# A change to a kernel

A Trainium2 kernel in raw Bass. Each change is traced through the code before it is run; then its result is given, and at the end why.

## The inputs

From the reference program:

~~~python
D_MODEL = 1024
BATCH = 1
SEQ = 1024
DEPTH = 1
DEC_BATCH = 1
DEC_SEQ = 32
PAST_LEN = 128
CHUNK = 64
D_POOL = 512
N_POOL_GROUPS = 4
POOL_GROUP = D_POOL // N_POOL_GROUPS
POOL_WINDOWS = (2, 4, 8, 16)
POOL_HIST = max(POOL_WINDOWS) - 1
D_CONV = 512
CONV_WIDTH = 31
CONV_HIST = CONV_WIDTH - 1
N_EXPERT_GROUPS = 4
EXPERTS_PER_GROUP = 8
TOP_K_INNER = 2
D_EXPERT = 256
IN_COLS = D_POOL + 2 * D_CONV + 2 * D_MODEL
RMS_EPS = 1e-6
LN_EPS = 1e-5
kernel_name = "gated_pool_conformer_hiermoe_stream"
_drawn_inputs = setup_inputs
def setup_inputs(seed: int = 0) -> dict:
    key = jax.random.key(seed)
    ks = jax.random.split(key, 24)
    n = lambda k, s, sc: jax.random.normal(k, s, jnp.float32) * sc
    G, E, F = N_EXPERT_GROUPS, EXPERTS_PER_GROUP, D_EXPERT
    return {
        'x_prompt': n(ks[0], (BATCH, SEQ, D_MODEL), 1.0),
        'x_sample': n(ks[1], (DEC_BATCH, DEC_SEQ, D_MODEL), 1.0),
        'state_pool': n(ks[2], (DEPTH, DEC_BATCH, POOL_HIST, D_POOL), 1.0),
        'state_conv': n(ks[3], (DEPTH, DEC_BATCH, CONV_HIST, D_CONV), 0.5),
        'g_mix': 1.0 + n(ks[4], (DEPTH, D_MODEL), 0.05),
        'w_in': n(ks[5], (DEPTH, D_MODEL, IN_COLS), D_MODEL ** -0.5),
        'w_pool_grp': n(ks[6], (DEPTH, N_POOL_GROUPS, POOL_GROUP, POOL_GROUP), POOL_GROUP ** -0.5),
        'pool_scale': 1.0 + n(ks[7], (DEPTH, D_POOL), 0.1),
        'w_pool_out': n(ks[8], (DEPTH, D_POOL, D_MODEL), D_POOL ** -0.5),
        'w_dw': n(ks[9], (DEPTH, CONV_WIDTH, D_CONV), CONV_WIDTH ** -0.5),
        'b_dw': n(ks[10], (DEPTH, D_CONV), 0.02),
        'ln_g': 1.0 + n(ks[11], (DEPTH, D_CONV), 0.05),
        'ln_b': n(ks[12], (DEPTH, D_CONV), 0.02),
        'w_conv_out': n(ks[13], (DEPTH, D_CONV, D_MODEL), D_CONV ** -0.5),
        'w_out': n(ks[14], (DEPTH, D_MODEL, D_MODEL), D_MODEL ** -0.5),
        'g_ffn': 1.0 + n(ks[15], (DEPTH, D_MODEL), 0.05),
        'w_rg': n(ks[16], (DEPTH, D_MODEL, G), D_MODEL ** -0.5),
        'b_rg': n(ks[17], (DEPTH, G), 0.01),
        'w_re': n(ks[18], (DEPTH, D_MODEL, G * E), D_MODEL ** -0.5),
        'b_re': n(ks[19], (DEPTH, G * E), 0.01),
        'w_gate': n(ks[20], (DEPTH, G, E, D_MODEL, F), D_MODEL ** -0.5),
        'w_up': n(ks[21], (DEPTH, G, E, D_MODEL, F), D_MODEL ** -0.5),
        'w_down': n(ks[22], (DEPTH, G, E, F, D_MODEL), F ** -0.5),
        'g_final': 1.0 + n(ks[23], (D_MODEL,), 0.05),
    }
def setup_inputs(seed=0):
    import zlib
    import numpy as np
    out = dict(_drawn_inputs(seed))
    spreads = {}
    factors = {'ln_b': 4.574, 'b_re': 3.455, 'b_rg': 5.94}
    for name, (base, spread) in spreads.items():
        noise = np.random.default_rng([zlib.crc32(name.encode()), seed]).standard_normal(out[name].shape)
        drawn = base * np.exp(spread * noise) if base else spread * noise
        out[name] = __import__('jax').numpy.asarray(drawn.astype(out[name].dtype))
    for name, factor in factors.items():
        out[name] = (out[name] * factor).astype(out[name].dtype)
    return out
~~~

## The kernel

This version passes the check below. Parts that the changes do not touch are left out, as marked.

~~~python
from contextlib import ExitStack
import concourse.bass as bass
from concourse import mybir
ACT = mybir.ActivationFunctionType
ALU = mybir.AluOpType
AX = mybir.AxisListType
F32 = mybir.dt.float32
F32R = mybir.dt.float32r
BF16 = mybir.dt.bfloat16
U32 = mybir.dt.uint32
I32 = mybir.dt.int32
P = 128
D = 1024
KD = D // P
# ... lines 15 to 17 left out
T = SEQ + DEC
TILES = (T + P - 1) // P
LAST = T - (TILES - 1) * P
XS, XN = 4, 3
CH = T // 3
CHUNKS = 3
D_POOL = 512
D_CONV = 512
GR = D_POOL // P
PH = 15
CW = 31
HIST = CW - 1
UW = PH + SEQ + PH + DEC
VW = HIST + SEQ + HIST + DEC
CWID = SEQ + HIST + DEC
G = 4
E = 8
GE = G * E
F = 256
KF = F // P
NR = G + GE
CAP = 104
# ... lines 40 to 47 stand in the diff
EARLY = 6
BATCHES = ((0, EARLY), (EARLY, TILES))
WIDE = max(b - a for a, b in BATCHES)
RMS_EPS = 1e-6
LN_EPS = 1e-5
def build(nc, I, O):
    with ExitStack() as ctx:
        def sem(name):
            return ctx.enter_context(nc.semaphore(name))
        cursor = [16512]
        def region(nbytes):
            o = cursor[0]
            cursor[0] += (nbytes + 31) // 32 * 32
            assert cursor[0] <= 229344, cursor
            return o
        def at(name, shape, dt, offset):
            return nc.alloc_sbuf_tensor_at(name, shape, dt, offset=offset)
        def small(name, shape, dt=F32):
            n = 4
            for s in shape[1:]:
                n *= s
            return at(name, shape, dt, region(n))
# ... lines 70 to 73 left out
        r_yp = region(2 * GR * T * 4)
        r_w = region(6 * KD * P * 4)
# ... lines 76 to 86 left out
        xs = at("xs", [P, XS, D], F32, r_yp)
        xn = at("xn", [P, XN, D], F32, r_yp + XS * D * 4)
        g_mix_b = at("g_mix_b", [P, D], F32, r_yp + (XS + XN) * D * 4)
# ... lines 90 to 92 left out
        W_AT = [(r_w + s * 4096, r_w + 12288 + s * 4096) for s in range(3)] + [(r_x, r_s + 4096)]
        w_raw = [at(f"w_raw{s}", [P, KD, P], F32, a) for s, (a, b) in enumerate(W_AT)]
        w_lo = [at(f"w_lo{s}", [P, KD, P], F32R, a) for s, (a, b) in enumerate(W_AT)]
        w_hi = [at(f"w_hi{s}", [P, KD, P], F32R, b) for s, (a, b) in enumerate(W_AT)]
# ... lines 97 to 104 left out
        assert 2 * UW * 4 <= 8704 and r_win + 8704 + T * 4 <= r_x
        d_hi = at("d_hi", [P, GR, T], F32R, r_yp)
        d_lo = at("d_lo", [P, GR, T], F32R, r_yp + GR * T * 4)
        y_hi = at("y_hi", [P, GR, T], F32R, r_yp)
        y_lo = at("y_lo", [P, GR, T], F32R, r_yp + GR * T * 4)
# ... lines 110 to 119 left out
        assert 24 * LN_W <= 2 * T * 4
        xr = at("xr", [P, 2, 512], F32, r_s)
        WO_AT = [[r_yp + q * 2 * T * 4 for q in range(4)], [r_uv + q * 8192 for q in range(4)]]
        wo_raw = [[at(f"wo_raw{h}{q}", [P, 2, 512], F32, o) for q, o in enumerate(WO_AT[h])] for h in range(2)]
        wo_lo = [[at(f"wo_lo{h}{q}", [P, 2, 512], F32R, o) for q, o in enumerate(WO_AT[h])] for h in range(2)]
        wo_hi = [[at(f"wo_hi{h}{q}", [P, 2, 512], F32R, o + 4096) for q, o in enumerate(WO_AT[h])] for h in range(2)]
        Gc = [at(f"Gc{j}", [P, T], F32, r_yp + (2 + j) * T * 4) for j in range(6)] + [S[:, 0, :], S[:, 1, :]]
# ... lines 127 to 137 left out
        h2 = at("h2", [P, 2, D], F32, r_w)
        h2T = at("h2T", [P, 2, KD, P], F32, r_w + 8192)
        g_ffn_b = at("g_ffn_b", [P, D], F32, r_w + 16384)
        w_r = at("w_r", [P, KD, NR], F32, r_w + 20480)
        b_r = at("b_r", [P, NR], F32, r_w + 21632)
        L = at("L", [P, TILES, NR], F32, r_w + 21792)
# ... lines 144 to 167 left out
        assert cur[0] <= r_wo + 4096
# ... lines 169 to 173 left out
        assert cur[0] <= r_s + 8448
        tg = const("tg", [P, WIDE, G], start=r_w + 23104)
# ... lines 176 to 178 left out
        te = const("te", [P, WIDE, E])
        oe = [const("oe0", [P, WIDE, E]), const("oe1", [P, WIDE, E])]
        oes = const("oes", [P, WIDE, E])
        g_col = const("g_col", [P, KD])
        assert cur[0] <= r_w + 24576
        Ek = const("Ek", [P, 2, TILES, GE], start=r_yp + 28320)
        A = const("A", [P, TILES, GE], BF16)
        tmp = const("tmp", [P, 2, WIDE, GE])
        assert cur[0] <= r_yp + 32768
        slot_f = const("slot_f", [P, CAP], start=r_yp + 32768)
        rank = const("rank", [P, 2, TILES])
        gmax = const("gmax", N9)
        dg = const("dg", [P, TILES, G])
        zsum = const("zsum", N9)
        ex = const("ex", N9)
        den = const("den", N9)
        ge8 = const("ge8", [P, PASSES - 1])
        assert cur[0] <= r_yp + 33792
        slot_rows = const("slot_rows", [P, 2, TILES, 2, GE], BF16, start=r_uv + 32768)
        assert cur[0] <= r_yp
        w_off = [r_yp, r_h, r_h + 24576, r_uv]
        wgu = [at(f"wgu{u}", [P, 2, KD, F], F32, w_off[u]) for u in range(WB)]
# ... lines 201 to 213 stand in the diff
        AT_hi = at("AT_hi", [P, KF, P], F32R, r_w + 2048)
        AT_lo = at("AT_lo", [P, KF, P], F32R, r_w + 3072)
        end_AT = [at("end_AT_hi", [P, KF, P], F32R, r_h + 57344), at("end_AT_lo", [P, KF, P], F32R, r_h + 58368)]
        wdn_hi = [at("wdn_hi0", [P, D], F32R, r_w + 20480), at("wdn_hi1", [P, D], F32R, r_w + 12288)]
        end_hi = [at(f"end_hi{c}", [P, D], F32R, r_h + 49152 + c * 4096) for c in range(KF)]
        wdn_lo = [at(f"wdn_lo{u}", [P, KF, D], F32R, w_off[u] + 16384) for u in range(WB)]
        yy = at("yy", [P, TILES, 2, D], F32, r_uv)
        assert r_uv + TILES * 2 * D * 4 <= r_w + 24576
        wts = const("wts", [P, TILES, 2], start=r_h + 65536)
        g_idx = const("g_idx", [P, GE])
        wrap = const("wrap", [P, GE])
        found = const("found", [P, GE])
        s_idx = const("s_idx", [P, GE])
        g_now = const("g_now", [P, 4], U32)
        s_now = const("s_now", [P, WB], U32)
        np_i = const("np_i", [P, 1], I32)
        assert cur[0] <= r_m
        g_fin_b = at("g_fin_b", [P, D], F32, r_h + 61440)
        sq3 = at("sq3", [P, 2, D], F32, r_s)
        half_sums = at("half_sums", [P, 2], F32, r_s + 8192)
        w_diag = at("w_diag", [P, len(SUMMED), 2, P], F32, r_h + 57344)
        end_diag = at("end_diag", [P, 2, P], F32, r_h + 53248)
        H2 = nc.dram_tensor("H2", (T, D), F32, kind="Internal").ap()
        YK = nc.dram_tensor("YK", (2 * T, D), F32, kind="Internal").ap()
        ps = ctx.enter_context(nc.psum_tensor("ps", [P, 8, 512], F32))
# ... lines 239 to 325 left out
        s_xtA = sem("s_xtA")
        s_xtD = sem("s_xtD")
# ... lines 328 to 331 left out
        s_dnhi = sem("s_dnhi")
# ... lines 333 to 351 left out
        s_gh = sem("s_gh")
# ... lines 353 to 359 left out
        xp = I["x_prompt"][0]
        block = ctx.enter_context(nc.Block())
        def x_rows(t):
            return (xp[t * P:(t + 1) * P, :], P) if t < TILES - 1 else (I["x_sample"][0], LAST)
        def wait(eng, s, v):
            if not isinstance(v, int) or v > 0:
                eng.wait_ge(s, v)
        def groups(eng, step, p):
            for i in range(2):
                for u in range(WB):
                    step(p, i, u)
            with eng.Fori(2, GE // WB - 1) as i:
                for u in range(WB):
                    step(p, i, u)
            for u in range(WB):
                step(p, GE // WB - 1, u)
        def rounds(eng, one):
            one(0)
            eng.wait_ge(s_np, 1)
            n = eng.value_load(np_i[0:1, 0:1], min_val=1, max_val=PASSES)
            with eng.If(n > 1):
# ... lines 381 to 386 stand in the diff
            return isinstance(i, int) and i == GE // WB - 1 and u >= WB - 2
        def runs(c, hist):
            a, b = c * CH, (c + 1) * CH
            out = []
            if a < SEQ:
                e = min(b, SEQ)
                out.append((0, hist + a, e - a))
            if b > SEQ:
                s = max(a, SEQ)
                out.append((s - a, 2 * hist + s, b - s))
            return out
        def turned(t, q, n):
            bank = (2 * t if t < 3 else 1 if t == 3 else 6) + q
            return ps[:, bank, :].rearrange("p (k t) -> p k t", k=4)[:, :, 0:n]
        GATE_P = D_POOL + 2 * D_CONV
        GATE_C = GATE_P + D
        PANELS = []
        for j in range(GR):
            PANELS += [("gb", j), ("ga", j), ("u", GR - 1 - j)]
        PANELS += [("gp", 0), ("gp", 1)]
        for j in range(KD - 2):
# ... lines 408 to 411 left out
        AT_PANEL = {p: m for m, p in enumerate(PANELS)}
# ... lines 413 to 421 left out
        EV_A = {p: i + 1 for i, p in enumerate(ev_A)}
        EV_D = {p: i + 1 for i, p in enumerate(ev_D)}
# ... lines 424 to 440 left out
            if kind == "co":
                return w_co_v[:, :, j * P:(j + 1) * P]
            col = {"u": 0, "ga": D_POOL, "gb": D_POOL + D_CONV, "gp": GATE_P, "gc": GATE_C}[kind] + j * P
            return w_in_v[:, :, col:col + P]
        GRP = [(g, c) for g in reversed(range(GR)) for c in range(CHUNKS)]
        LAST_CO = NPAN - 1
        w_po_v = I["w_pool_out"][0].rearrange("(k p) m -> p k m", p=P)
        w_co_v = I["w_conv_out"][0].rearrange("(k p) m -> p k m", p=P)
        w_out_v = I["w_out"][0].rearrange("(k p) m -> p k m", p=P)
        M_TILES = [(0, 2), (2, 5), (5, TILES - 1)]
        def by_tile(j, a, b):
            return M[:, j, a * P:b * P].rearrange("p (t c) -> p t c", c=P)
        def m_ready(t):
            return KD - 1 + next(c + 1 for c in range(CHUNKS) if t < M_TILES[c][1] or c == CHUNKS - 1)
        TAIL = [TILES - 1] + list(range(TILES - 1))
        LN_PIECES = [(a, min(LN_W, CWID - a)) for a in range(0, CWID, LN_W)]
        END = TAIL[-1]
        ADDED = [t for t in TAIL[:-1] if t not in SUMMED]
        LEFT, RIGHT = slice(0, 512), slice(512, 1024)
        def total(t, n):
            return ps[:, t:t + 2, :].rearrange("p h d -> p (h d)") if t in SUMMED else x1[0:n, t, :]
# ... lines 462 to 468 stand in the diff
        FIND_BANK, FIND_AGAIN = 2, 4
        @block.sync
        def _(sp):
            def panel_load(m):
                s, K = slot_of(m), depth(m)
                if m > FIRST:
                    sp.wait_ge(s_mm, mm_count(slot_before(m), 2))
                sp.dma_start(w_raw[s][:, 0:K], panel_source(m)).then_inc(s_w[s], 16)
            def wo_load(h, q):
                sp.dma_start(wo_raw[h][q][:], w_out_v[:, 2 * q:2 * q + 2, h * 512:(h + 1) * 512]).then_inc(s_wo[h][q], 16)
            def residual_load(n):
                h, t = divmod(n, TILES)
                src, rows = x_rows(t)
                sp.dma_start(xr[0:rows, n % 2, :], src[:, h * 512:(h + 1) * 512]).then_inc(s_xr[n % 2], 16)
            for t in range(TILES):
                src, n = x_rows(t)
                if t >= XS:
                    sp.wait_ge(s_xn, t - XS + 1)
                sp.dma_start(xs[0:n, t % XS, :], src).then_inc(s_x[t % XS], 16)
                if t == 0:
                    sp.dma_start(g_mix_b[:], I["g_mix"][0].partition_broadcast(P)).then_inc(s_const, 16)
                if t in (2, 3, 4):
                    panel_load(t - 2)
                if t == 5:
                    for q, v in enumerate(("b_dw", "ln_g", "ln_b", "pool_scale")):
# ... lines 494 to 547 left out
            def load(e, it, u, which, wait_used=True):
                parts = ((gate_v, wgu[u][:, 0], s_gp, PAIRS), (up_v, wgu[u][:, 1], s_gp, PAIRS), (down_v, wdn[u][:], s_down, 1))
                for n, (src, dst, s_used, each) in enumerate(parts):
# ... lines 551 to 554 left out
                    s1 = src[e] if isinstance(e, int) else src[bass.ds(e, 1)].rearrange("a p k f -> (a p) k f")
# ... lines 556 to 598 left out
            for i, t in enumerate(TAIL[:-1]):
                store(i, t)
            for h, cols in enumerate((LEFT, RIGHT)):
# ... lines 602 to 606 left out
        def _(pool):
# ... lines 608 to 645 left out
            for h in range(2):
                pool.wait_ge(s_res, (h + 1) * TILES)
                cols = slice(h * 512, (h + 1) * 512)
# ... lines 649 to 687 left out
        def _(act):
            def h_hi_copy(t):
                n = P if t < TILES - 1 else LAST
                act.wait_ge(s_xT, t + 1)
                for q in range(2):
                    a = act.activation(h_hi[:, 4 * q:4 * q + 4, t * P:t * P + n], turned(t, q, n), ACT.Copy)
                a.then_inc(s_hhi, 1)
            def split_hi(m):
                s, K = slot_of(m), depth(m)
                act.wait_ge(s_w[s], 16 * load_count(m))
                act.activation(w_hi[s][:, 0:K], w_raw[s][:, 0:K], ACT.Copy).then_inc(s_whi, 1)
# ... lines 699 to 705 left out
            for t in range(TILES):
# ... lines 707 to 714 left out
                if t == 6:
                    act.wait_ge(s_ident, 2)
                    grow(V, 0, 0, 0, HIST, ACT.Copy)
                if t == 8:
                    grow(U, GR - 1, 2, 0, PH, ACT.Copy)
                    grow(V, 0, 0, 1, HIST, ACT.Copy)
# ... lines 721 to 731 left out
            act.activation(grp_hi[:], grp_raw[:], ACT.Copy).then_inc(s_grphi, 1)
            grow(U, GR - 1, 2, 1, PH, ACT.Copy)
            grow(V, 0, 0, 2, HIST, ACT.Sigmoid)
            grow(U, GR - 1, 2, 2, PH, ACT.Copy)
            def diff_hi(n):
                g = GR - 1 - n
                act.wait_ge(s_diff, n + 1)
                act.activation(d_hi[:, g, :], diff[:], ACT.Copy).then_inc(s_dhi, 1)
            def group_hi(i):
                g, c = GRP[i]
                act.wait_ge(s_grp, i + 1)
                act.activation(y_hi[:, g, c * CH:(c + 1) * CH], ps[:, 6 + i % 2, 0:CH], ACT.Copy,
# ... lines 744 to 747 left out
            def evict(m, c):
# ... lines 749 to 751 left out
                elif kind == "u":
                    grow(U, j, m, c, PH, ACT.Copy)
# ... lines 754 to 782 left out
            def m_hi(j):
                act.wait_ge(s_madd, 3 * (j + 1))
                act.activation(m_parts[:, 0, j], by_tile(j, 0, TILES - 1), ACT.Copy)
                act.activation(m_parts_end[:, 0, j], M[:, j, FULL:T], ACT.Copy).then_inc(s_mhi, 1)
            def wo_split_hi(h, q):
                act.wait_ge(s_wo[h][q], 16)
                act.activation(wo_hi[h][q][:], wo_raw[h][q][:], ACT.Copy).then_inc(s_wohi, 1)
# ... lines 790 to 838 left out
            for c in range(CHUNKS):
                act.wait_ge(s_madd, 3 * (KD - 1) + c + 1)
                a, b = M_TILES[c]
                op = act.activation(m_parts[:, 0, KD - 1, a:b], by_tile(KD - 1, a, b), ACT.Copy)
                if c == CHUNKS - 1:
                    op = act.activation(m_parts_end[:, 0, KD - 1], M[:, KD - 1, FULL:T], ACT.Copy)
# ... lines 845 to 847 left out
            def h2_turned(t):
# ... lines 849 to 851 left out
                for q in range(2):
                    src = ps[:, 4 + q, :].rearrange("p (k t) -> p k t", k=4)[:, :, 0:n]
                    a = act.activation(h2T[:, t % 2, 4 * q:4 * q + 4, 0:n], src, ACT.Copy)
                a.then_inc(s_h2c, 1)
            def rows_low(q):
                lo, hi = BATCHES[q]
                for k in range(2):
                    act.wait_ge(s_ek, 2 * q + k + 1)
                    act.activation(slot_rows[:, k, lo:hi, 1], Ek[:, k, lo:hi], ACT.Copy, scale=row_lo[:]).then_inc(s_lo, 1)
            for t in range(TILES):
                n = P if t < TILES - 1 else LAST
                if t == TILES - 2:
                    rows_low(0)
                act.wait_ge(s_res, TILES + t + 1)
                wait(act, s_sq2, t)
                act.activation(squares2[0:n, :], x1[0:n, t, :], ACT.Square, accum_out=sumsq[0:n, t:t + 1]).then_inc(s_sq2, 1)
                act.wait_ge(s_sq2, t + 1)
                act.activation(rstd[0:n, t:t + 1], sumsq[0:n, t:t + 1], ACT.Sqrt, scale=1.0 / D,
                               bias=eps_rms[0:n, :]).then_inc(s_std2, 1)
                if t < TILES - 1:
                    h2_turned(t)
# ... lines 873 to 898 stand in the diff
                    wait(act, s_down, it)
                act.activation(out[:, :, 0:CAP], act_turned(u), ACT.Copy).then_inc(s_athi, 1)
            def y_out(it, u, uses):
                act.wait_ge(s_down, it + 1)
                wait(act, s_ys[u], 16 * uses)
                act.activation(Y[u][0:CAP, 0:512], ps[0:CAP, 4 + 2 * (u % 2), :], ACT.Copy).then_inc(s_yA, 1)
# ... lines 905 to 912 stand in the diff
                if last(i, u):
                    act.wait_ge(s_tx, it + 1)
                    down_hi(p, i, u, end_hi)
                act.wait_ge(s_gp, (it + 1) * PAIRS)
# ... lines 917 to 925 stand in the diff
                    y_out(it - 1, (u - 1) % WB, p * (GE // WB) + i + (u - 1) // WB)
                if not last(i, u):
                    at_hi(u, it, AT_hi)
                if not last(i, u):
                    wait(act, s_down, it)
# ... lines 931 to 946 stand in the diff
            act.activation(sumsq[:, 0:1], eps_rms[:], ACT.Sqrt).then_inc(s_yend, 1)
            for i, t in enumerate(TAIL[:-1]):
                n = P if t < TILES - 1 else LAST
                if t in SUMMED:
                    act.wait_ge(s_ps, SUMMED.index(t) + 1)
                else:
                    act.wait_ge(s_fa, ADDED.index(t) + 1)
                wait(act, s_fq, i - 1)
                act.activation(sq3[0:n, i % 2, :], total(t, n), ACT.Square, accum_out=sumsq[0:n, t:t + 1]).then_inc(s_fq, 1)
                act.wait_ge(s_fq, i + 1)
                act.activation(rstd[0:n, t:t + 1], sumsq[0:n, t:t + 1], ACT.Sqrt, scale=1.0 / D,
                               bias=eps_rms[0:n, :]).then_inc(s_fs, 1)
            act.wait_ge(s_fa, len(ADDED) + 1)
            act.activation(sq3[:, 0, LEFT], x1[:, END, LEFT], ACT.Square, accum_out=half_sums[:, 0:1]).then_inc(s_fq, 1)
            act.wait_ge(s_ps, len(SUMMED) + 1)
            act.activation(sq3[:, 1, LEFT], ps[:, 1, :], ACT.Square, accum_out=half_sums[:, 1:2]).then_inc(s_fq, 1)
            act.wait_ge(s_fa, len(ADDED) + 2)
            act.activation(rstd[:, END:END + 1], sumsq[:, END:END + 1], ACT.Sqrt, scale=1.0 / D, bias=eps_rms[:]).then_inc(s_fs, 1)
        @block.vector
        def _(dve):
            def h_lo_split(t):
                n = P if t < TILES - 1 else LAST
                dve.wait_ge(s_hhi, t + 1)
                for q in range(2):
                    d = dve.tensor_tensor(h_lo[:, 4 * q:4 * q + 4, t * P:t * P + n], turned(t, q, n),
                                          h_hi[:, 4 * q:4 * q + 4, t * P:t * P + n].bitcast(F32), ALU.subtract)
                d.then_inc(s_hlo, 1)
            def split_lo(m):
                s, K = slot_of(m), depth(m)
                dve.wait_ge(s_whi, m + 1)
                dve.tensor_tensor(w_lo[s][:, 0:K], w_raw[s][:, 0:K], w_hi[s][:, 0:K].bitcast(F32),
                                  ALU.subtract).then_inc(s_wlo, 1)
# ... lines 979 to 998 left out
            dve.tensor_tensor(grp_lo[:], grp_raw[:], grp_hi[:].bitcast(F32), ALU.subtract).then_inc(s_grplo, 1)
# ... lines 1000 to 1048 left out
            def pool_group(m):
# ... lines 1050 to 1059 left out
                dve.scalar_tensor_tensor(out=diff[:, w - 1:SEQ], in0=src[:, PH + w - 1:PH + SEQ], scalar=1.0 / w,
                                         in1=U[:, g, PH + w - 1:PH + SEQ], op0=ALU.mult, op1=ALU.subtract)
                dve.wait_ge(s_pool, pooled[0])
                dve.tensor_tensor(diff[:, 0:w - 1], diff[:, 0:w - 1], U[:, g, PH:PH + w - 1], ALU.subtract)
                dve.scalar_tensor_tensor(out=diff[:, SEQ:T], in0=src[:, UW - DEC:UW], scalar=1.0 / w,
                                         in1=U[:, g, UW - DEC:UW], op0=ALU.mult, op1=ALU.subtract).then_inc(s_diff, 1)
            def diff_lo(n):
# ... lines 1067 to 1069 left out
                dve.tensor_tensor(d_lo[:, g, :], diff[:], d_hi[:, g, :].bitcast(F32), ALU.subtract).then_inc(s_dlo, 1)
            def group_lo(i):
                g, c = GRP[i]
                dve.wait_ge(s_yhi, i + 1)
                dve.scalar_tensor_tensor(out=y_lo[:, g, c * CH:(c + 1) * CH], in0=ps[:, 6 + i % 2, 0:CH],
                                         scalar=vecs[:, SCALE + g:SCALE + g + 1],
                                         in1=y_hi[:, g, c * CH:(c + 1) * CH].bitcast(F32),
                                         op0=ALU.mult, op1=ALU.subtract).then_inc(s_ylo, 1)
# ... lines 1078 to 1099 left out
            def m_lo(j):
                dve.wait_ge(s_mhi, j + 1)
                dve.tensor_tensor(m_parts[:, 1, j], by_tile(j, 0, TILES - 1), m_parts[:, 0, j].bitcast(F32), ALU.subtract)
                dve.tensor_tensor(m_parts_end[:, 1, j], M[:, j, FULL:T], m_parts_end[:, 0, j].bitcast(F32),
                                  ALU.subtract).then_inc(s_mlo, 1)
            def wo_split_lo(h, q):
                dve.wait_ge(s_wohi, 4 * h + q + 1)
                dve.tensor_tensor(wo_lo[h][q][:], wo_raw[h][q][:], wo_hi[h][q][:].bitcast(F32), ALU.subtract).then_inc(s_wolo, 1)
            def wide(ap, w):
                return ap.unsqueeze(1).to_broadcast((P, GR, w))
            halves = [0]
            def ln_add(src, q, w, s_done):
                dve.tensor_tensor(ln_pairs[:, q, :, 0:w], src[:, 0:2], src[:, 2:4], ALU.add).then_inc(s_half, 1)
                halves[0] += 1
                dve.wait_ge(s_half, halves[0])
# ... lines 1115 to 1127 left out
            def ln_centre(p):
                a, w = LN_PIECES[p]
                dve.wait_ge(s_mean, p + 1)
                dve.tensor_tensor(C[:, :, a:a + w], C[:, :, a:a + w], wide(ps[:, 6, 0:w], w), ALU.subtract).then_inc(s_cen, 1)
# ... lines 1132 to 1137 left out
            def swish_split(p):
# ... lines 1139 to 1143 left out
                dve.tensor_tensor(a_lo[:, :, a:e], C[:, :, a:e], a_hi[:, :, a:e].bitcast(F32), ALU.subtract).then_inc(s_alo, 1)
# ... lines 1145 to 1231 left out
            for c in range(CHUNKS):
                dve.wait_ge(s_mhi, KD + c)
                a, b = M_TILES[c]
                op = dve.tensor_tensor(m_parts[:, 1, KD - 1, a:b], by_tile(KD - 1, a, b),
                                       m_parts[:, 0, KD - 1, a:b].bitcast(F32), ALU.subtract)
                if c == CHUNKS - 1:
                    op = dve.tensor_tensor(m_parts_end[:, 1, KD - 1], M[:, KD - 1, FULL:T],
                                           m_parts_end[:, 0, KD - 1].bitcast(F32), ALU.subtract)
# ... lines 1240 to 1335 left out
            dve.wait_ge(s_h2T, TILES)
            dve.wait_ge(s_lg, TILES - 2)
            for q in range(2):
                src = ps[:, 4 + q, :].rearrange("p (k t) -> p k t", k=4)[:, :, 0:LAST]
                d = dve.tensor_copy(h2T[:, (TILES - 1) % 2, 4 * q:4 * q + 4, 0:LAST], src)
            d.then_inc(s_h2cD, 1)
            root2(TILES - 1)
            logit_row(TILES - 1)
            choose(1)
            place(1)
            def passes_and_weights():
                dve.tensor_tensor(dg[:], L[:, :, 0:G], b3(gmax[:], G), ALU.subtract).then_inc(s_ra, 1)
                dve.tensor_tensor(ex[:], m2[:], m1[:], ALU.subtract).then_inc(s_ra, 1)
                dve.wait_ge(s_cnt, 1)
                chain(dve.tensor_reduce(nmax[:], ps[:, 5, 0:GE], AX.X, ALU.max))
                chain(dve.tensor_tensor(ge8[:], nmax[:].to_broadcast((P, PASSES - 1)), thr[:], ALU.is_gt))
                chain(dve.tensor_reduce(np_f[:], ge8[:], AX.X, ALU.add))
                dve.tensor_scalar(np_i[:], np_f[:], 1.0, None, ALU.add).then_inc(s_np, 1)
                dve.wait_ge(s_re, 2)
                chain(dve.tensor_reduce(zsum[:], dg[:], AX.X, ALU.add))
                chain(dve.tensor_scalar(den[:], ex[:], 1.0, None, ALU.add))
# ... lines 1357 to 1370 stand in the diff
                dve.tensor_copy(g_now[0:CAP, u:u + 1], column(g_idx, e)).then_inc(s_gc, 1)
            def y_out(it, u, uses, e):
                dve.wait_ge(s_down, it + 1)
                wait(dve, s_ys[u], 16 * uses)
                dve.tensor_copy(s_now[0:CAP, u:u + 1], column(s_idx, e))
                dve.tensor_copy(Y[u][0:CAP, 512:1024], ps[0:CAP, 5 + 2 * (u % 2), :]).then_inc(s_yD, 1)
            def at_lo(u, it, parts):
                dve.wait_ge(s_athi, it + 1)
# ... lines 1379 to 1386 stand in the diff
                it = p * GE + i * WB + u
                b = u % 2
                if not (isinstance(i, int) and i == GE // WB - 1):
                    g_column(i * WB + u + WB, u)
                if last(i, u):
                    down_lo(it, u, end_hi)
                dve.wait_ge(s_sg, it + 1)
                wait(dve, s_tact, it)
# ... lines 1395 to 1403 stand in the diff
                        dve.memset(half[:, :, CAP:P].bitcast(F32), 0.0)
                    at_lo(u, it, end_AT)
                if not (isinstance(i, int) and i == 0 and u == 0):
                    y_out(it - 1, (u - 1) % WB, p * (GE // WB) + i + (u - 1) // WB, i * WB + u - 1)
                if not last(i, u):
                    at_lo(u, it, (AT_hi, AT_lo))
                if not last(i, u):
# ... lines 1411 to 1417 stand in the diff
                    step_no[0] += 1
                    op.then_inc(s_prep, 1)
                    dve.wait_ge(s_prep, p * PREP + step_no[0])
                if not isinstance(p, int):
                    for k in range(2):
                        placed(k, 0, TILES).then_inc(s_where, 1)
                dve.wait_ge(s_rows, p + 1)
                slots = ps[0:CAP, FIND_BANK if isinstance(p, int) else FIND_AGAIN, 0:4 * GE]
                parts = slots.rearrange("p (h e) -> p e h", h=4)
                prep(dve.tensor_reduce(found[0:CAP, 0:WB], parts[:, 0:WB, :], AX.X, ALU.add))
                dve.tensor_scalar(g_now[0:CAP, 0:WB], found[0:CAP, 0:WB], -1.0, TOP, ALU.mult, ALU.add).then_inc(s_gc, WB)
                prep(dve.tensor_reduce(found[0:CAP, WB:GE], parts[:, WB:GE, :], AX.X, ALU.add))
                prep(dve.tensor_scalar(g_idx[0:CAP], found[0:CAP], -1.0, TOP, ALU.mult, ALU.add))
                prep(dve.tensor_scalar(s_idx[0:CAP], found[0:CAP], -2.0, 2.0 * TOP, ALU.mult, ALU.add))
                prep(dve.tensor_reduce(wrap[0:CAP], slots[:, 2 * GE:4 * GE].rearrange("p (h e) -> p e h", h=2), AX.X, ALU.add))
                prep(dve.scalar_tensor_tensor(out=s_idx[0:CAP], in0=wrap[0:CAP], scalar=0.0, in1=s_idx[0:CAP],
                                              op0=ALU.is_gt, op1=ALU.add))
                prep(dve.tensor_scalar(rank[:], rank[:], -float(CAP), None, ALU.add))
                if isinstance(p, int):
                    dve.wait_ge(s_cnt, 1)
                for half in (XT[:], XT_hi[:].bitcast(F32), XT_lo[:].bitcast(F32)):
                    prep(dve.memset(half[:, :, CAP:P], 0.0))
                if isinstance(p, int):
                    dve.wait_ge(s_h2st[0], 16 * ((TILES + 1) // 2))
# ... lines 1442 to 1453 stand in the diff
            for q, t in enumerate(SUMMED + (END,)):
                for k in range(2):
                    dve.tensor_scalar((end_diag if t == END else w_diag[:, q])[:, k, :], ident[:], wts[:, t, k:k + 1], None, ALU.mult).then_inc(s_wd, 1)
            def rows_of(t):
                return P if t < TILES - 1 else LAST
            def add_expert(t, k, s_done):
                n = rows_of(t)
                dve.scalar_tensor_tensor(out=x1[0:n, t, :], in0=yy[0:n, t, k, :], scalar=wts[0:n, t, k:k + 1],
                                         in1=x1[0:n, t, :], op0=ALU.mult, op1=ALU.add).then_inc(s_done, 1)
            def add(t):
                dve.wait_ge(s_yy[t], 16)
                add_expert(t, 0, s_f1)
                dve.wait_ge(s_f1, ADDED.index(t) + 1)
                add_expert(t, 1, s_fa)
            def finish(t):
                i, n = TAIL.index(t), rows_of(t)
                dve.wait_ge(s_fs, i + 1)
                dve.reciprocal(rstd[0:n, t:t + 1], rstd[0:n, t:t + 1]).then_inc(s_fr, 1)
                dve.wait_ge(s_fr, i + 1)
                dve.scalar_tensor_tensor(out=x1[0:n, t, :], in0=total(t, n), scalar=rstd[0:n, t:t + 1],
                                         in1=g_fin_b[0:n, :], op0=ALU.mult, op1=ALU.mult).then_inc(s_fo, 1)
            dve.wait_ge(s_gfin, 16)
# ... lines 1476 to 1498 left out
            for cols, half in ((LEFT, x1[:, END, LEFT]), (RIGHT, ps[:, 1, :])):
                dve.scalar_tensor_tensor(out=x1[:, END, cols], in0=half, scalar=rstd[:, END:END + 1],
                                         in1=g_fin_b[:, cols], op0=ALU.mult, op1=ALU.mult).then_inc(s_fo, 1)
        @block.tensor
        def _(pe):
            def product(m, c, hi, lo):
                s, K = slot_of(m), depth(m)
                for k in range(K):
                    for q, (a, r) in enumerate(((w_hi, hi), (w_hi, lo), (w_lo, hi))):
# ... lines 1508 to 1565 left out
            def grouped(i):
# ... lines 1567 to 1576 left out
                for q, (a, r) in enumerate(((grp_hi, d_hi), (grp_hi, d_lo), (grp_lo, d_hi))):
# ... lines 1578 to 1666 left out
            def out_part(n, ks):
                h, t = divmod(n, TILES)
                for k in ks:
# ... lines 1670 to 1676 left out
                    for q, (a, w) in enumerate(((hi, wo_hi), (lo, wo_hi), (hi, wo_lo))):
# ... lines 1678 to 1716 left out
            def x_turn(it, u, quarter):
                pe.wait_ge(s_xg[u], 16 * (quarter + 1))
                wait(pe, s_xtA, it)
                wait(pe, s_xtD, it)
# ... lines 1721 to 1724 left out
            def act_turn(it, u):
                pe.wait_ge(s_prod, it + 1)
                turned_in = act_out[0:CAP, :].rearrange("r (p c) -> r c p", c=KF)
                for c in range(KF):
                    m = pe.transpose(ps[:, 2 + u % 2, c * P:c * P + CAP], turned_in[:, c, :], ident[0:CAP, 0:CAP])
                m.then_inc(s_tact, 1)
            def down(it, u, halves, turned, columns=(0, 1)):
                A_hi, A_lo = turned
                b = u % 2
                pe.wait_ge(s_act, it + 1)
                wait(pe, s_yA, it - 1)
                wait(pe, s_yD, it - 1)
                pe.wait_ge(s_dnlo, it + 1)
                for h in columns:
                    cols = slice(h * 512, (h + 1) * 512)
                    for c in range(KF):
                        for q, (a, w) in enumerate(((A_hi, halves[c][:, cols]), (A_lo, halves[c][:, cols]),
                                                    (A_hi, wdn_lo[u][:, c, cols]))):
                            m = pe.matmul(ps[:, 4 + 2 * b + h, :], a[:, c, :], w, start=(c + q == 0),
                                          stop=(c == KF - 1 and q == 2))
                if columns[-1] == 1:
                    m.then_inc(s_down, 1)
            def step(p, i, u):
                it = p * GE + i * WB + u
                b = u % 2
                both = ps[:, 2 + b, :].rearrange("p (h f) -> p h f", h=2)
                if isinstance(i, int) and i == 0 and u == 0:
                    pe.wait_ge(s_prep, (p + 1) * PREP)
# ... lines 1753 to 1767 stand in the diff
                if last(i, u):
                    down(it - 1, u - 1, wdn_hi, (AT_hi, AT_lo), (0,))
                    act_turn(it, u)
                    down(it - 1, u - 1, wdn_hi, (AT_hi, AT_lo), (1,))
                else:
                    if not (isinstance(i, int) and i == 0 and u == 0):
                        down(it - 1, (u - 1) % WB, wdn_hi, (AT_hi, AT_lo))
                    act_turn(it, u)
            def one(p):
                if isinstance(p, int):
                    keep_running(0, 14)
                else:
                    wait(pe, s_yA, p * GE)
                    for k in range(2):
                        pe.wait_ge(s_where, 2 * p + 2 + k + 1)
                        for t in range(TILES):
                            m = pe.matmul(ps[0:CAP, FIND_AGAIN, 2 * k * GE:2 * (k + 1) * GE], where[:, k, t, :],
                                          slot_rows[:, k, t].rearrange("p h e -> p (h e)"),
                                          start=(t == 0), stop=(t == TILES - 1))
                    m.then_inc(s_rows, 1)
                x_turn(p * GE, 0, p * (GE // WB))
# ... lines 1789 to 1838 left out
~~~

## The check

Each version is built for the chip and then run in the instruction-level simulator with its race detector on. The run must end, and the outputs must be finite and agree with the reference within bounds. A version can fail by a data race, a semaphore race, a deadlock, NaN or inf, wrong values, a read of memory that it has not written, or a refusal by the build. The simulator fills memory that was never written with NaN and refuses most reads of bytes that still belong to an earlier tile. The race detector takes semaphore waits and drains, with what follows from them, as order. Queue order serves between TensorE's matmuls and transposes, except in the row-tile case below; on another engine it does not order a compute instruction's write after an earlier compute instruction's read, whatever the distance. It also counts as data races, when nothing orders them, two engines on one PSUM bank and 32-partition quadrant, reads included; two matmuls from different row tiles of one tiling mode into one bank and quadrant; and two Pool instructions in which different Q7 cores both read or both write the same 16 partitions, the cores being counted from each operand's start partition. A wait on an engine's compute instruction covers its earlier compute instructions. Most reads of SBUF or PSUM bytes last written under another tensor's name are refused, padding included.

## Change 1, to the kernel above

~~~diff
--- before.py
+++ after.py
@@ -40,8 +40,8 @@
 PASSES = (T + CAP - 1) // CAP
 TOP = 2048.0
 WB = 4
-WHOLE = 1
-PIECES = [slice(c, min(c + 2, KD)) for c in range(WHOLE, KD, 2)]
+WHOLE_EXPERTS = 4
+PIECES = [slice(c, min(c + 2, KD)) for c in range(0, KD, 2)]
 PAIRS = len(PIECES)
 AHEAD = 2
 SUMMED = (0, 2, 4, 6)
@@ -201,13 +201,13 @@
         wdn = [at(f"wdn{u}", [P, KF, D], F32, w_off[u] + 16384) for u in range(WB)]
         X = at("X", [P, 4, D], F32, r_h + 49152)
         Y = [at(f"Y{u}", [P, D], F32, o) for u, o in enumerate((r_uv + 24576, r_uv + 28672, r_s + 4352, r_wo))]
-        XT = at("XT", [P, WHOLE, P], F32, r_yp + 24576)
-        XT_hi = at("XT_hi", [P, KD - WHOLE, P], F32R, r_yp + 24576 + WHOLE * P * 4)
-        XT_lo = at("XT_lo", [P, KD - WHOLE, P], F32R, r_yp + 24576 + KD * P * 4)
-        assert 24576 + (2 * KD - WHOLE) * P * 4 <= 32768
+        XT_hi = at("XT_hi", [P, KD, P], F32R, r_yp + 24576)
+        XT_lo = at("XT_lo", [P, KD, P], F32R, r_yp + 24576 + KD * P * 4)
+        assert 24576 + (2 * KD) * P * 4 <= 32768
         wgu_lo = [at(f"wgu_lo{u}", [P, 2, KD, F], F32R, w_off[u]) for u in range(WB)]
         wgu_hi = [at(f"wgu_hi{j}", [P, 2, 2, F], F32R, (r_w + 4096, r_w + 8192, r_s, r_w + 16384)[j])[:, :, 0:PIECES[j].stop - PIECES[j].start]
                   for j in range(PAIRS)]
+        XT = at("XT", [P, 1, P], F32, r_w + 4096)
         where = at("where", [P, 2, TILES, CAP], BF16, r_yp + 24576)
         sg = at("sg", [P, F], F32, r_w)
         act_out = at("act_out", [P, F], F32, r_w + 1024)
@@ -381,6 +381,12 @@
                 with eng.Fori(1, n) as p:
                     one(p)
             return n
+        def whole(i, n):
+            return isinstance(i, int) and i * WB + n < WHOLE_EXPERTS
+        def chunks_of(j, first):
+            return slice(1, 2) if first and j == 0 else PIECES[j]
+        def places_of(j, first):
+            return slice(1, 2) if first and j == 0 else slice(0, PIECES[j].stop - PIECES[j].start)
         def last(i, u):
             return isinstance(i, int) and i == GE // WB - 1 and u == WB - 1
         def ending(i, u):
@@ -462,7 +468,7 @@
         def act_turned(u):
             return ps[:, 2 + u % 2, 0:KF * P].rearrange("p (c t) -> p c t", c=KF)[:, :, 0:CAP]
         def split_chunks(rows=P):
-            return ps[:, 0:2, :].rearrange("p b (c t) -> p (b c) t", c=4)[:, WHOLE:KD, 0:CAP]
+            return ps[:, 0:2, :].rearrange("p b (c t) -> p (b c) t", c=4)[:, :, 0:CAP]
         BIAS, LN_G, LN_B, SCALE = 0, GR, 2 * GR, 3 * GR
         PREP = 10
         RANK_BANK = (7, 3)
@@ -873,26 +879,29 @@
             act.wait_ge(s_xg8, 2)
             act.wait_ge(s_rs2, TILES)
             act.activation(h2[0:LAST, 0, :], h2[0:LAST, 0, :], ACT.Copy, scale=rstd[0:LAST, TILES - 1:TILES]).then_inc(s_h2e, 1)
-            def gate_hi(it, u, loads, j):
+            def gate_hi(it, u, loads, j, first):
                 act.wait_ge(s_wl[u], 32 * loads)
                 wait(act, s_gp, (it - 1) * PAIRS + j + 1)
-                act.activation(wgu_hi[j][:], wgu[u][:, :, PIECES[j], :], ACT.Copy).then_inc(s_gh, 1)
+                act.activation(wgu_hi[j][:, :, places_of(j, first), :], wgu[u][:, :, chunks_of(j, first), :], ACT.Copy).then_inc(s_gh, 1)
             act.wait_ge(s_h2st[1], 16 * (TILES // 2))
             act.wait_ge(s_lg, TILES)
             for j in range(PAIRS):
                 act.wait_ge(s_wl[0], 32)
-                act.activation(wgu_hi[j][:], wgu[0][:, :, PIECES[j], :], ACT.Copy).then_inc(s_gh, 1)
+                act.activation(wgu_hi[j][:, :, places_of(j, True), :], wgu[0][:, :, chunks_of(j, True), :], ACT.Copy).then_inc(s_gh, 1)
             rows_low(1)
             def exponentials():
                 act.wait_ge(s_ra, 1)
                 act.activation(dg[:], dg[:], ACT.Exp).then_inc(s_re, 1)
                 act.wait_ge(s_ra, 2)
                 act.activation(ex[:], ex[:], ACT.Exp).then_inc(s_re, 1)
-            def x_turned(it):
+            def x_turned(it, first):
                 act.wait_ge(s_tx, it + 1)
                 wait(act, s_gp, it * PAIRS)
-                act.activation(XT[:, :, 0:CAP], ps[:, 0, :].rearrange("p (c t) -> p c t", c=4)[:, 0:WHOLE, 0:CAP], ACT.Copy)
-                act.activation(XT_hi[:, :, 0:CAP], split_chunks(), ACT.Copy).then_inc(s_xtA, 1)
+                if first:
+                    act.activation(XT[:, :, 0:CAP], split_chunks()[:, 0:1, :], ACT.Copy)
+                    act.activation(XT_hi[:, 1:KD, 0:CAP], split_chunks()[:, 1:KD, :], ACT.Copy).then_inc(s_xtA, 1)
+                else:
+                    act.activation(XT_hi[:, :, 0:CAP], split_chunks(), ACT.Copy).then_inc(s_xtA, 1)
             def at_hi(u, it, out):
                 act.wait_ge(s_tact, it + 1)
                 if out is AT_hi:
@@ -905,8 +914,7 @@
             def down_hi(p, i, u, halves):
                 act.wait_ge(s_wn[u], 16 * (p * (GE // WB) + i + 1))
                 for c in range(KF):
-                    op = act.activation(halves[c][:], wdn[u][:, c, :], ACT.Copy)
-                op.then_inc(s_dnhi, 1)
+                    act.activation(halves[c][:], wdn[u][:, c, :], ACT.Copy).then_inc(s_dnhi, 1)
             def step(p, i, u):
                 it = p * GE + i * WB + u
                 b = u % 2
@@ -917,9 +925,9 @@
                 wait(act, s_prod, it)
                 act.activation(sg[0:CAP, :], ps[0:CAP, 2 + b, 0:F], ACT.Silu).then_inc(s_sg, 1)
                 if not last(i, u):
-                    x_turned(it + 1)
+                    x_turned(it + 1, whole(i, u + 1))
                     for j in range(AHEAD, PAIRS):
-                        gate_hi(it + 1, (u + 1) % WB, p * (GE // WB) + i + (u + 1) // WB + 1, j)
+                        gate_hi(it + 1, (u + 1) % WB, p * (GE // WB) + i + (u + 1) // WB + 1, j, whole(i, u + 1))
                 if last(i, u):
                     at_hi(u, it, end_AT[0])
                 if not (isinstance(i, int) and i == 0 and u == 0):
@@ -931,16 +939,16 @@
                     down_hi(p, i, u, wdn_hi)
                 if not ending(i, u):
                     for j in range(AHEAD):
-                        gate_hi(it + 2, (u + 2) % WB, p * (GE // WB) + i + (u + 2) // WB + 1, j)
+                        gate_hi(it + 2, (u + 2) % WB, p * (GE // WB) + i + (u + 2) // WB + 1, j, whole(i, u + 2))
             def one(p):
                 if not isinstance(p, int):
                     for j in range(PAIRS):
-                        gate_hi(p * GE, 0, p * (GE // WB) + 1, j)
-                x_turned(p * GE)
+                        gate_hi(p * GE, 0, p * (GE // WB) + 1, j, True)
+                x_turned(p * GE, True)
                 if isinstance(p, int):
                     exponentials()
                 for j in range(AHEAD):
-                    gate_hi(p * GE + 1, 1, p * (GE // WB) + 1, j)
+                    gate_hi(p * GE + 1, 1, p * (GE // WB) + 1, j, True)
                 groups(act, step, p)
                 y_out(p * GE + GE - 1, WB - 1, (p + 1) * (GE // WB) - 1)
             rounds(act, one)
@@ -1357,14 +1365,17 @@
                 chain(dve.tensor_tensor(den[:], den[:], zsum[:], ALU.mult))
                 chain(dve.reciprocal(wts[:, :, 0], den[:]))
                 chain(dve.tensor_tensor(wts[:, :, 1], wts[:, :, 0], ex[:], ALU.mult))
-            def gate_lo(it, u, j):
+            def gate_lo(it, u, j, first):
                 dve.wait_ge(s_gh, it * PAIRS + j + 1)
-                dve.tensor_tensor(wgu_lo[u][:, :, PIECES[j], :], wgu[u][:, :, PIECES[j], :], wgu_hi[j][:].bitcast(F32),
+                dve.tensor_tensor(wgu_lo[u][:, :, chunks_of(j, first), :], wgu[u][:, :, chunks_of(j, first), :],
+                                  wgu_hi[j][:, :, places_of(j, first), :].bitcast(F32),
                                   ALU.subtract).then_inc(s_gl, 1)
-            def x_turned(it):
+            def x_turned(it, first):
                 dve.wait_ge(s_xtA, it + 1)
                 wait(dve, s_gp, it * PAIRS)
-                dve.tensor_tensor(XT_lo[:, :, 0:CAP], split_chunks(), XT_hi[:, :, 0:CAP].bitcast(F32), ALU.subtract).then_inc(s_xtD, 1)
+                a = 1 if first else 0
+                dve.tensor_tensor(XT_lo[:, a:KD, 0:CAP], split_chunks()[:, a:KD, :], XT_hi[:, a:KD, 0:CAP].bitcast(F32),
+                                  ALU.subtract).then_inc(s_xtD, 1)
             def column(ap, e):
                 return ap[0:CAP, e:e + 1] if isinstance(e, int) else ap[0:CAP, bass.ds(e, 1)]
             def g_column(e, u):
@@ -1379,8 +1390,8 @@
                 dve.tensor_tensor(parts[1][:, :, 0:CAP], act_turned(u), parts[0][:, :, 0:CAP].bitcast(F32),
                                   ALU.subtract).then_inc(s_act, 1)
             def down_lo(it, u, halves):
-                dve.wait_ge(s_dnhi, it + 1)
                 for c in range(KF):
+                    dve.wait_ge(s_dnhi, it * KF + c + 1)
                     op = dve.tensor_tensor(wdn_lo[u][:, c, :], wdn[u][:, c, :], halves[c][:].bitcast(F32), ALU.subtract)
                 op.then_inc(s_dnlo, 1)
             def step(p, i, u):
@@ -1395,9 +1406,9 @@
                 dve.tensor_tensor(act_out[0:CAP, :], sg[0:CAP, :], ps[0:CAP, 2 + b, F:2 * F], ALU.mult).then_inc(s_prod, 1)
                 nu = (u + 1) % WB
                 if not last(i, u):
-                    x_turned(it + 1)
+                    x_turned(it + 1, whole(i, u + 1))
                     for j in range(AHEAD, PAIRS):
-                        gate_lo(it + 1, nu, j)
+                        gate_lo(it + 1, nu, j, whole(i, u + 1))
                 if last(i, u):
                     dve.wait_ge(s_tx, it)
                     for half in end_AT:
@@ -1411,7 +1422,7 @@
                     down_lo(it, u, wdn_hi)
                 if not ending(i, u):
                     for j in range(AHEAD):
-                        gate_lo(it + 2, (u + 2) % WB, j)
+                        gate_lo(it + 2, (u + 2) % WB, j, whole(i, u + 2))
             def one(p):
                 step_no = [0]
                 def prep(op):
@@ -1442,12 +1453,12 @@
                     for half in (AT_hi, AT_lo):
                         chain(dve.memset(half[:, :, CAP:P].bitcast(F32), 0.0))
                 for j in range(PAIRS):
-                    gate_lo(p * GE, 0, j)
-                x_turned(p * GE)
+                    gate_lo(p * GE, 0, j, True)
+                x_turned(p * GE, True)
                 if isinstance(p, int):
                     passes_and_weights()
                 for j in range(AHEAD):
-                    gate_lo(p * GE + 1, 1, j)
+                    gate_lo(p * GE + 1, 1, j, True)
                 groups(dve, step, p)
                 y_out(p * GE + GE - 1, WB - 1, (p + 1) * (GE // WB) - 1, GE - 1)
             rounds(dve, one)
@@ -1753,15 +1764,17 @@
                 pe.wait_ge(s_xtA, it + 1)
                 wait(pe, s_act, it - 1)
                 pe.wait_ge(s_wl[u], 32 * (p * (GE // WB) + i + 1))
-                for c in range(WHOLE):
-                    pe.matmul(both, XT[:, c, :], wgu[u][:, :, c, :], start=(c == 0), stop=False)
+                first = whole(i, u)
+                if first:
+                    pe.matmul(both, XT[:, 0, :], wgu[u][:, :, 0, :], start=True, stop=False)
                 pe.wait_ge(s_xtD, it + 1)
                 for j in range(PAIRS):
                     pe.wait_ge(s_gl, it * PAIRS + j + 1)
-                    for k, c in enumerate(range(PIECES[j].start, PIECES[j].stop)):
+                    for c in range(chunks_of(j, first).start, chunks_of(j, first).stop):
+                        k = c - PIECES[j].start
                         for q, (a, w) in enumerate(((XT_hi, wgu_hi[j][:, :, k, :]), (XT_lo, wgu_hi[j][:, :, k, :]),
                                                     (XT_hi, wgu_lo[u][:, :, c, :]))):
-                            m = pe.matmul(both, a[:, c - WHOLE, :], w, start=(c + q == 0), stop=(c == KD - 1 and q == 2))
+                            m = pe.matmul(both, a[:, c, :], w, start=(c + q == 0), stop=(c == KD - 1 and q == 2))
                     m.then_inc(s_gp, 1)
                 if not last(i, u):
                     x_turn(it + 1, (u + 1) % WB, p * (GE // WB) + i + (u + 1) // WB)
~~~

### Trace

1. The diff, hunk by hunk.
- Constants: `WHOLE` goes, `WHOLE_EXPERTS = 4`; `PIECES` becomes (0,2),(2,4),(4,6),(6,8); `PAIRS` stays 4.
- Layout: `XT_hi`, `XT_lo` grow to 8 chunks at `r_yp + 24576` and `r_yp + 28672`; `XT` becomes [P,1,P] at `r_w + 4096`.
- New helpers `whole`, `chunks_of`, `places_of`.
- `split_chunks` covers all 8 chunks of banks 0 and 1.
- ACT `gate_hi`, the prologue and `x_turned` take `first`.
- ACT `down_hi` increments `s_dnhi` per chunk.
- ACT `step` and `one` pass `whole(...)` or `True`.
- DVE `gate_lo`, `x_turned` take `first`; `down_lo` waits `s_dnhi` per chunk; `step`, `one` pass the flag.
- PE `step`: the fp32 matmul on `XT` only when `first`; weight place `k = c - PIECES[j].start`; `a[:, c, :]`.

2. Flags across engines. PE uses `whole(i, u)`: true for i = 0, u = 0..3. ACT and DVE build expert it+1 with `whole(i, u+1)`: at i = 0, u = 0,1,2 true, u = 3 false (4 < 4). For it+2: u = 0,1 true, u = 2,3 false. Experts 0 and 1 get `True` in `one`. Inside `Fori`, i is no int and the flag is false; i = 1 and i = 7 give 4+ and 28+. All three engines agree on experts 0..3 of every pass.

3. Accumulation. For `first`: the `XT` matmul has `start=True`; j = 0 runs c = 1 only, k = 1, which matches `places_of` = slice(1,2); `c + q == 0` never holds. Otherwise c = 0, q = 0 starts the group. `stop` falls at c = 7, q = 2 either way. `s_gp`, `s_gh`, `s_gl` still rise 4 per expert, so their waits keep their values.

4. `s_dnhi`: expert it brings it to 2·it+1, then 2·it+2. DVE waits `it * KF + c + 1`: 1, 2 for it = 0; 63, 64 for it = 31. Both increments sit on ACT instructions, and the Trainium skill, "PSUM — Partial Sum Buffer", calls the ScalarE queue strict FIFO with updates firing on completion. No other printed line waits on `s_dnhi`; the count is consistent.

5. Space. The assert gives 24576 + 8192 = 32768, equal to the limit. `XT_lo` ends at `r_yp + 32768`, where `slot_f` starts. `wgu_hi[0]` is [P,2,2,F], 4096 bytes from `r_w + 4096`: (h0,k0) at 0..1024, (h0,k1) 1024..2048, (h1,k0) 2048..3072, (h1,k1) 3072..4096. `XT` takes bytes 0..512, inside (h0,k0). For whole experts only k = 1 is written, so `XT` and the weights coexist.

6. When do the k = 0 bytes change owner? ACT step 2 calls `gate_hi(4, 0, 2, 0, False)`, which writes all of `wgu_hi[0]`. Earlier in the same step, `x_turned(3, True)` has written `XT` for expert 3. PE reads `XT` for expert 3 in its step 3. The wait in `gate_hi` is `s_gp >= (4-1)*4 + 0 + 1 = 13`, incremented by the last j = 0 matmul of expert 3, which follows the `XT` matmul on the PE queue. So the overwrite comes after the read, and after the ACT write of `XT` through `s_xtA` → PE → `s_gp`. Is 13 reachable? PE step 3 needs `s_xtA >= 4`, `s_xtD >= 4`, `s_gl >= 13` (gate_lo(3, j=0), DVE step 1), all issued earlier; the value 13 is the same as before the change.

7. Later passes. `x_turned(p*32, True)` writes `XT` over bytes that expert p·32−1 read as weights; it waits `s_gp >= it * PAIRS` = 128p, covering those matmuls, and DVE's read of `wgu_hi[0]` precedes them through `s_gl`. PE reads only k = 1 of `wgu_hi[0]` in experts 0..3, written under its name.

8. First write of `XT` over `h2` slot 1 (`r_w + 4096..8192`). ACT has waited `s_h2st[1] >= 64` and `s_lg >= TILES` before the prologue, the waits that protected the full write of `wgu_hi[0]`; the `XT` copy is later on the same queue.

9. Padding columns of `XT`. ACT writes columns 0:104; PE reads `XT[:, 0, :]`, all 128. The padding comes from DVE in `one`: `for half in (XT[:], ...): prep(dve.memset(half[:, :, CAP:P], 0.0))`. It runs each pass, so columns 104:128 are under the name `XT` before the read, ordered by `pe.wait_ge(s_prep, (p + 1) * PREP)`. The prep count is 7 + 3 = 10 = `PREP`. They survive until expert 4's weights arrive (step 6). The `XT_hi`/`XT_lo` memsets cover all 8 chunks, and chunk 0 is written in 0:104 from expert 4 on before it is read.

10. That memset now lands at `r_w + 4096 + 416..512`, in `h2[:, 1, 104:128]`; before the change it landed in `r_yp`. What orders it after the last reads of `h2` slot 1? Slot 1 serves the odd tiles; its reader is the DMA store to `H2` counted on `s_h2st[1]` (4 stores, 64). DVE's printed waits ahead of the memset include `s_h2T >= TILES`, `s_lg >= TILES - 2`, `s_rows >= 1`, `s_cnt >= 1`. The wait `s_h2st[0] >= 80` comes after the memsets, and it is the even slot.

11. Does `s_rows` bring the store in? The PE slot-finding matmuls read `slot_rows[..., 1]`, written by ACT `rows_low(1)`, which signals `s_lo`. In ACT's order `rows_low(1)` stands after `act.wait_ge(s_h2st[1], 16 * (TILES // 2))`. The matmul reads `slot_rows[:, k, t]` for all tiles, both halves, so in the passing code it must follow `s_lo` for batch 1 (tiles 6..8). Chain: store of tile 7 → `s_h2st[1]` = 64 → ACT `rows_low(1)` → `s_lo` → PE matmul → `s_rows` → DVE memset. The pass-0 PE lines are left out; the chain rests on the printed data dependency. ACT's prologue writes to `wgu_hi[0]` touch bytes 1024..2048 and 3072..4096 only, clear of the memset.

12. The memset in pass p ≥ 1 overwrites bytes of `wgu_hi[0]` read by PE for expert 32p−1. DVE waits `s_rows >= p+1`, incremented by a PE matmul later than those reads. ACT's earlier write for that expert precedes them through `s_gh` and `s_gl`. ACT's `gate_hi(p*GE, ..., True)` stays on k = 1.

13. The extra chunk of `XT_lo`, `r_yp + 32256..32768`, lies in `tmp` (`Ek` 28320..30624, `A` to 31200, `tmp` to 32736). The old `XT_lo` already reached 32256 inside `tmp`; the same memset instruction now reaches further. `tmp` users are left out. If `tmp` is used in later passes, it shares bytes with `XT_lo` columns that each pass rewrites: padding by the memset, columns 0:104 by `x_turned`. `XT_hi` chunk 0 takes the bytes the old `XT` held, overlapping `where`, read by PE before `s_rows`.

14. PSUM banks 0 and 1. ACT reads them after `s_tx`, DVE after `s_xtA`, PE rewrites after `s_xtA` and `s_xtD`; the `XT` copy precedes the signalling copy on ACT, and a wait covers earlier instructions. Precision: chunk 0 moves to the three-term split that the other seven chunks use.

15. Weighing. No fault is certain. The riskiest new accesses are the overwrite of `XT` by expert 4's weights, closed by `wait(act, s_gp, (it - 1) * PAIRS + j + 1)` = 13, and the memset into `h2` slot 1, closed through `act.wait_ge(s_h2st[1], ...)` and the `s_lo`, `s_rows` chain. A data race there is the remaining risk. The forecast is a pass.

Verdict before the run: it passes the check (chance of passing: 80 in 100).

### Result

The version passed the check.

## Why change 1 passed

A near version read memory that it had not written, or went out of bounds:

~~~text
RuntimeError: Attempt to read data for sbuf tensor XT_200 (id: 157) accessed memory that's potentially conflicting with
  - XT_lo_191 (line 64, 
~~~

From that version to this one:

~~~diff
--- before.py
+++ after.py
@@ -208,5 +208,5 @@
         wgu_hi = [at(f"wgu_hi{j}", [P, 2, 2, F], F32R, (r_w + 4096, r_w + 8192, r_s, r_w + 16384)[j])[:, :, 0:PIECES[j].stop - PIECES[j].start]
                   for j in range(PAIRS)]
-        XT = at("XT", [P, 1, P], F32, r_yp + 24576 + KD * P * 4)
+        XT = at("XT", [P, 1, P], F32, r_w + 4096)
         where = at("where", [P, 2, TILES, CAP], BF16, r_yp + 24576)
         sg = at("sg", [P, F], F32, r_w)
@@ -471,5 +471,5 @@
             return ps[:, 0:2, :].rearrange("p b (c t) -> p (b c) t", c=4)[:, :, 0:CAP]
         BIAS, LN_G, LN_B, SCALE = 0, GR, 2 * GR, 3 * GR
-        PREP = 9
+        PREP = 10
         RANK_BANK = (7, 3)
         FIND_BANK, FIND_AGAIN = 2, 4
@@ -1447,5 +1447,5 @@
                 if isinstance(p, int):
                     dve.wait_ge(s_cnt, 1)
-                for half in (XT_hi[:].bitcast(F32), XT_lo[:].bitcast(F32)):
+                for half in (XT[:], XT_hi[:].bitcast(F32), XT_lo[:].bitcast(F32)):
                     prep(dve.memset(half[:, :, CAP:P], 0.0))
                 if isinstance(p, int):
~~~

The exposed access is `pe.matmul(both, XT[:, 0, :], ...)`. It reads all 128 columns of `XT`, while ACT's `x_turned` writes only `0:CAP`, 104 of them. The rule comes from the check and the message: most reads of bytes last written under another tensor's name are refused, padding included.

Two things satisfy it. `XT[:]` stands in the memset loop, so columns 104:128 are zeroed under `XT`'s name each pass, and `PREP = 10` (7 + 3) makes PE's `s_prep` wait cover that memset. And `XT` sits at `r_w + 4096`, in the k = 0 place of `wgu_hi[0]`, which `places_of` leaves unwritten for experts 0 to 3. Expert 4's copy overwrites it only after `s_gp >= 13`.

The near version put `XT` at `r_yp + 24576 + KD * P * 4`, on chunk 0 of `XT_lo`, and dropped its memset with `PREP = 9`. The padding was then last written by the `XT_lo` memset, which fits the message's `XT_200` against `XT_lo_191`; that matmul is the only printed reader of `XT`. Restoring the memset alone would likely not help, since `XT_lo`'s follows it (not run). Those bytes held zeros, so harm on a chip is not shown (not run).

The trace in hindsight. Step 9 decided it: padding zeroed under the name `XT`, prep count 7 + 3 = 10. Steps 5 and 6 supplied the placement and the wait at 13.

Step 13 is false in "`r_yp + 32256..32768`, lies in `tmp`": `tmp` ends at 32736, so the last 32 bytes lie beyond it. Step 14 is too wide in "chunk 0 moves to the three-term split": that holds from expert 4 on, while experts 0 to 3 of each pass keep the single fp32 matmul on `XT`.

Step 10 (slot 1 serving the odd tiles, its readers), step 11 (the pass-0 `s_lo` to `s_rows` chain) and step 13 (users of `tmp`) rested on left-out lines. The result settles, for the simulator only, that the memset into `h2` slot 1 and the longer `XT_lo` are ordered.

To carry over. When a change moves a tile onto bytes of another tensor and a matmul reads it wider than its producer writes, check that the padding columns are last written under the moved tile's own name, and that the wait count before the read includes that write.
